# Sliding-window attention pipelined across head pairs: four-deep weight and statistics rings, scores issued three blocks ahead, values and gates carried into the next unit

A Trainium2 kernel in raw Bass, reviewed for correctness before it was run.

## The reference

~~~python
import jax, jax.numpy as jnp
from jax import lax
import numpy as np
D_MODEL = 1024
BATCH = 1
SEQ = 1024
DEPTH = 2
CHUNK = 64
N_META = 16
HEAD_DIM = 64
SB_HEADS = D_MODEL // 2 // HEAD_DIM
SWA_Q_HEADS = D_MODEL // 2 // HEAD_DIM
SWA_KV_HEADS = SWA_Q_HEADS // 4
SWA_GROUP = SWA_Q_HEADS // SWA_KV_HEADS
SWA_WINDOW = 128
WINDOW_CHUNKS = SWA_WINDOW // CHUNK
SB_BLOCK = 128
ROPE_THETA = 10000.0
NORM_EPS = 1e-6
SB_WIDTH = SB_HEADS * HEAD_DIM
SWA_Q_WIDTH = SWA_Q_HEADS * HEAD_DIM
SWA_KV_WIDTH = SWA_KV_HEADS * HEAD_DIM
D_MIX = SB_WIDTH + SWA_Q_WIDTH
D_IN = 4 * SB_WIDTH + 2 * SWA_Q_WIDTH + 2 * SWA_KV_WIDTH
kernel_name = "hybrid_stickbreak_swa_sink_meta"
def rmsnorm(x, g):
    xf = x.astype(jnp.float32)
    y = xf * lax.rsqrt(jnp.mean(xf * xf, axis=-1, keepdims=True) + NORM_EPS)
    return (y * g.astype(jnp.float32)).astype(x.dtype)
def rope(x, pos):
    half = HEAD_DIM // 2
    inv = jnp.power(ROPE_THETA, -jnp.arange(half, dtype=jnp.float32) / half)
    ang = pos.astype(jnp.float32)[:, None] * inv[None, :]
    cos = jnp.cos(ang)[None, :, None, :]
    sin = jnp.sin(ang)[None, :, None, :]
    xf = x.astype(jnp.float32)
    x1, x2 = xf[..., :half], xf[..., half:]
    return jnp.concatenate([x1 * cos - x2 * sin, x2 * cos + x1 * sin], axis=-1).astype(x.dtype)
def stick_breaking_attention(q, k, v):
    B, L = q.shape[0], q.shape[1]
    S = L - N_META
    scale = HEAD_DIM ** -0.5
    qf = q.astype(jnp.float32) * scale
    kf = k.astype(jnp.float32)
    vf = v.astype(jnp.float32)
    def block(q_start, nq):
        nk = q_start + nq
        z = jnp.einsum('bqhd,bkhd->bhqk', qf[:, q_start:nk], kf[:, :nk])
        t = q_start + jnp.arange(nq)
        s = jnp.arange(nk)
        causal = s[None, :] < t[:, None]
        log_beta = jax.nn.log_sigmoid(z)
        log_1m = jnp.where(causal, log_beta - z, 0.0)
        tail = lax.cumsum(log_1m, axis=3, reverse=True) - log_1m
        a = jnp.where(causal, jnp.exp(log_beta + tail), 0.0)
        return jnp.einsum('bhqk,bkhd->bqhd', a, vf[:, :nk])
    outs = [block(0, N_META)]
    outs += [block(N_META + i * SB_BLOCK, SB_BLOCK) for i in range(S // SB_BLOCK)]
    return jnp.concatenate(outs, axis=1).reshape(B, L, SB_WIDTH)
def _softmax_with_sink(logits, sink):
    sink_col = jnp.broadcast_to(sink, logits.shape[:-1] + (1,))
    return jax.nn.softmax(jnp.concatenate([logits, sink_col], axis=-1), axis=-1)[..., :-1]
def _band(xc):
    n = xc.shape[1]
    pad_tail = [(0, 0)] * (xc.ndim - 2)
    parts = [jnp.pad(xc, [(0, 0), (w, 0)] + pad_tail)[:, :n] for w in range(WINDOW_CHUNKS - 1, -1, -1)]
    return jnp.concatenate(parts, axis=2)
def sliding_window_gqa(q, k, v, sinks):
    B, L = q.shape[0], q.shape[1]
    S = L - N_META
    n = S // CHUNK
    scale = HEAD_DIM ** -0.5
    qf = q.astype(jnp.float32).reshape(B, L, SWA_KV_HEADS, SWA_GROUP, HEAD_DIM) * scale
    kf = k.astype(jnp.float32)
    vf = v.astype(jnp.float32)
    sink = sinks.astype(jnp.float32).reshape(SWA_KV_HEADS, SWA_GROUP)
    qm, qr = qf[:, :N_META], qf[:, N_META:]
    km, kr = kf[:, :N_META], kf[:, N_META:]
    vm, vr = vf[:, :N_META], vf[:, N_META:]
    s_mm = jnp.einsum('bqhgd,bkhd->bhgqk', qm, km)
    p_mm = _softmax_with_sink(s_mm, sink[None, :, :, None, None])
    o_m = jnp.einsum('bhgqk,bkhd->bqhgd', p_mm, vm)
    qc = qr.reshape(B, n, CHUNK, SWA_KV_HEADS, SWA_GROUP, HEAD_DIM)
    kb = _band(kr.reshape(B, n, CHUNK, SWA_KV_HEADS, HEAD_DIM))
    vb = _band(vr.reshape(B, n, CHUNK, SWA_KV_HEADS, HEAD_DIM))
    s_band = jnp.einsum('bnqhgd,bnkhd->bhgnqk', qc, kb)
    key_shift = WINDOW_CHUNKS - 1 - jnp.arange(WINDOW_CHUNKS * CHUNK) // CHUNK
    valid = jnp.arange(n)[:, None] >= key_shift[None, :]
    s_band = jnp.where(valid[:, None, :], s_band, -jnp.inf)
    s_meta = jnp.einsum('bnqhgd,bkhd->bhgnqk', qc, km)
    p = _softmax_with_sink(jnp.concatenate([s_meta, s_band], axis=-1),
                           sink[None, :, :, None, None, None])
    o_r = (jnp.einsum('bhgnqk,bkhd->bnqhgd', p[..., :N_META], vm)
           + jnp.einsum('bhgnqk,bnkhd->bnqhgd', p[..., N_META:], vb))
    o_r = o_r.reshape(B, S, SWA_KV_HEADS, SWA_GROUP, HEAD_DIM)
    return jnp.concatenate([o_m, o_r], axis=1).reshape(B, L, SWA_Q_WIDTH)
def hybrid_layer(h, pos, norm_g, w_in, w_out, sinks):
    B, L = h.shape[0], h.shape[1]
    u = rmsnorm(h, norm_g)
    proj = jnp.einsum('bld,de->ble', u, w_in)
    widths = [SB_WIDTH] * 4 + [SWA_Q_WIDTH, SWA_KV_WIDTH, SWA_KV_WIDTH, SWA_Q_WIDTH]
    splits = np.cumsum(widths)[:-1].tolist()
    sb_q, sb_k, sb_v, sb_g, sw_q, sw_k, sw_v, sw_g = jnp.split(proj, splits, axis=-1)
    sb_o = stick_breaking_attention(sb_q.reshape(B, L, SB_HEADS, HEAD_DIM),
                                    sb_k.reshape(B, L, SB_HEADS, HEAD_DIM),
                                    sb_v.reshape(B, L, SB_HEADS, HEAD_DIM))
    sb_o = sb_o * jax.nn.silu(sb_g.astype(jnp.float32))
    qr = rope(sw_q.reshape(B, L, SWA_Q_HEADS, HEAD_DIM), pos)
    kr = rope(sw_k.reshape(B, L, SWA_KV_HEADS, HEAD_DIM), pos)
    sw_o = sliding_window_gqa(qr, kr, sw_v.reshape(B, L, SWA_KV_HEADS, HEAD_DIM), sinks)
    sw_o = sw_o * jax.nn.silu(sw_g.astype(jnp.float32))
    mix = jnp.concatenate([sb_o, sw_o], axis=-1).astype(h.dtype)
    return h + jnp.einsum('ble,ed->bld', mix, w_out)
def setup_inputs(seed: int = 0) -> dict:
    key = jax.random.key(seed)
    ks = jax.random.split(key, 7)
    f32 = jnp.float32
    x = jax.random.normal(ks[0], (BATCH, SEQ, D_MODEL), f32)
    meta_tokens = jax.random.normal(ks[1], (N_META, D_MODEL), f32)
    norm_g = 1.0 + 0.02 * jax.random.normal(ks[2], (DEPTH, D_MODEL), f32)
    w_in = jax.random.normal(ks[3], (DEPTH, D_MODEL, D_IN), f32) * D_MODEL ** -0.5
    w_out = jax.random.normal(ks[4], (DEPTH, D_MIX, D_MODEL), f32) * D_MIX ** -0.5
    sinks = 0.5 * jax.random.normal(ks[5], (DEPTH, SWA_Q_HEADS), f32)
    final_norm_g = 1.0 + 0.02 * jax.random.normal(ks[6], (D_MODEL,), f32)
    return {"x": x, "meta_tokens": meta_tokens, "norm_g": norm_g, "w_in": w_in,
            "w_out": w_out, "sinks": sinks, "final_norm_g": final_norm_g}
def reference(x, meta_tokens, norm_g, w_in, w_out, sinks, final_norm_g):
    B = x.shape[0]
    meta = jnp.broadcast_to(meta_tokens.astype(x.dtype)[None], (B, N_META, D_MODEL))
    h = jnp.concatenate([meta, x], axis=1)
    pos = jnp.arange(h.shape[1], dtype=jnp.int32)
    for l in range(DEPTH):
        h = hybrid_layer(h, pos, norm_g[l], w_in[l], w_out[l], sinks[l])
    return rmsnorm(h, final_norm_g)[:, N_META:]
_drawn_inputs = setup_inputs
def setup_inputs(seed=0):
    import zlib
    import numpy as np
    out = dict(_drawn_inputs(seed))
    spreads = {}
    factors = {'norm_g': 4.528, 'sinks': 64.0, 'final_norm_g': 7.493}
    for name, (base, spread) in spreads.items():
        noise = np.random.default_rng([zlib.crc32(name.encode()), seed]).standard_normal(out[name].shape)
        drawn = base * np.exp(spread * noise) if base else spread * noise
        out[name] = __import__('jax').numpy.asarray(drawn.astype(out[name].dtype))
    for name, factor in factors.items():
        out[name] = (out[name] * factor).astype(out[name].dtype)
    return out
~~~

## The kernel before

This version passed the check below.

Parts that the change does not touch are left out, as marked.

~~~python
from contextlib import ExitStack
import numpy as np
import concourse.bass as bass
from concourse import mybir
F32 = mybir.dt.float32
F32R = mybir.dt.float32r
BF16 = mybir.dt.bfloat16
ACT = mybir.ActivationFunctionType
ALU = mybir.AluOpType
AX = mybir.AxisListType
DEPTH, D, SEQ, META = 2, 1024, 1024, 16
L = META + SEQ
HD = 64
PAIRS = 4
KT = D // 128
BLOCKS = 1 + SEQ // 128
DIN = 3328
SCALE = HD ** -0.5
EPS = 1e-6
MASKED = -1e30
CHUNKS = [(0, 352), (352, 344), (696, 344)]
CMAX = 352
IN_TILES = DIN // 128
TILES = IN_TILES + KT
Z_RING, T_RING, PT_RING, O_RING = 2, 2, 5, 2
def q_start(b):
    return 0 if b == 0 else META + 128 * (b - 1)
def n_queries(b):
    return META if b == 0 else 128
def key_segments(b):
    nk = META + 128 * b
    n = -(-nk // 512)
    step = -(-nk // (8 * n)) * 8
    cuts = list(range(0, nk, step)) + [nk]
    return [(cuts[i], cuts[i + 1]) for i in reversed(range(len(cuts) - 1))]
def tile_order():
    order = []
    for p in range(PAIRS):
        order += [("v", p, 1024 + 128 * p), ("q", p, 128 * p), ("k", p, 512 + 128 * p), ("g", p, 1536 + 128 * p)]
    order += [("sk", 0, 2560), ("sv", 0, 2688), ("sq", 0, 2048)]
    for s in range(PAIRS):
        order += ([("sq", s + 1, 2048 + 64 * (s + 1))] if s + 1 < PAIRS else []) + [("sg", s, 2816 + 64 * s)]
    return order
ORDER = tile_order()
TILE_OF = {(kind, p): j for j, (kind, p, _) in enumerate(ORDER)}
WEIGHT = dict(Z=1.0, T=0.6, T_meta=0.4, AV=0.6, AV_meta=0.4, SZ=1.0, SD=0.3, ST=0.7, SAV=0.5)
OUT_ORDER = [0, 2, 1, 3, 4, 5, 6, 7]
def layer_steps():
    def proj(kind, p):
        j = TILE_OF[kind, p]
        return [[("proj", j, c)] for c in range(2)] + [[("proj", j, 2)] + ([("split_w", j + 2)] if j + 2 < TILES else [])]
    def sb_unit(p):
        v, q, k, g = (proj(kind, p) for kind in "vqkg")
        v[2].append(("shift_v", p))
        q[0].append(("turn_v", p, 0))
        q[1] += [("turn_v", p, 1), ("turn_v", p, 2)]
        return v + q + k + g
    def swa_start():
        k, v, q = proj("sk", 0), proj("sv", 0), proj("sq", 0)
        v[0].insert(0, ("rope_k",))
        q[0] += [("turn_sv", 0), ("turn_sv", 1)]
        q[1] += [("turn_sv", 2), ("turn_sv", 3), ("turn_sv", 4)]
        return k + v + q + [[("rope_q", 0)]]
    def swa_unit(s):
        g = proj("sg", s)
        if s + 1 == PAIRS:
            return g + [[("split_mix", e)] for e in range(KT - 1)]
        g[0].append(("rope_q", s + 1))
        return proj("sq", s + 1) + g
    def lagged(turn, value):
        for step in value:
            waiting.append(step)
        return turn + [waiting.pop(0) for _ in range(len(waiting) - len(value))]
    def sb_attention(p):
        scores = [[("Z", p, b, i) for i in range(len(key_segments(b)))] for b in range(BLOCKS)]
        out = scores[0] + scores[1]
        for b in range(BLOCKS):
            for n in range(-(-b // 4)):
                tiles = tuple(range(1 + 4 * n, min(5 + 4 * n, b + 1)))
                out += lagged([("T", p, b, 0, tiles), ("T", p, b, 1, tiles)], [("AV", p, b, tiles, n == 0)])
            out += lagged([("T_meta", p, b)], [("AV_meta", p, b)])
            if b + 2 < BLOCKS:
                out += scores[b + 2]
        return [(WEIGHT[step[0]], step) for step in out + lagged([], [])]
    def swa_attention(s):
        out = [("SZ", s, 0), ("SZ", s, 1), ("SD", s, 0)]
        for b in range(BLOCKS):
            out += lagged([("ST", s, b)], [("SAV", s, b)])
            out += [("SD", s, b + 1)] if b + 1 < BLOCKS else []
            out += [("SZ", s, b + 2)] if b + 2 < BLOCKS else []
        return [(WEIGHT[step[0]], step) for step in out + lagged([], [])]
    def merge(weighted, fill):
        total, at, n, out = sum(w for w, _ in weighted), 0.0, 0, []
        for w, step in weighted:
            out.append(step)
            at += w
            while n < len(fill) and (n + 0.5) * total <= at * len(fill):
                out += fill[n]
                n += 1
        for rest in fill[n:]:
            out += rest
        return out
    waiting = []
    flat = lambda tasks: [step for task in tasks for step in task]
    steps = [("split_w", 0), ("split_w", 1)] + [("norm", c) for c in range(3)] + flat(sb_unit(0))
    for p in range(PAIRS):
        fill = sb_unit(p + 1) if p + 1 < PAIRS else swa_start()
        steps += merge(sb_attention(p), fill)
    for s in range(PAIRS):
        steps += merge(swa_attention(s), swa_unit(s)) + [("gate", s)]
    steps.append(("split_mix", KT - 1))
    for t in range(KT):
        steps += flat(proj_out(t))
    return steps
def proj_out(i):
    j = IN_TILES + i
    return [[("proj", j, c)] for c in range(2)] + [[("proj", j, 2)] + ([("split_w", j + 2)] if j + 2 < TILES else [])]
STEPS = layer_steps()
def ring_uses():
    proj, z, turn, pt, av = {}, {}, {}, {}, {}
    np_, nz, nt, npt, nav = 0, 0, 0, 0, 0
    pt_left = {}
    proj_read, turn_read, pt_filled = [], [], []
    rotated, copies, v_parts = 0, 0, 0
    for step in STEPS:
        kind = step[0]
        if kind in ("norm", "proj"):
            proj[step] = np_
            np_ += 1
            if kind == "norm":
                proj_read.append(("norm_read", step[1] + 1))
            elif step[1] >= IN_TILES:
                proj_read.append(("h_ready", 3 * (step[1] - IN_TILES) + step[2] + 1))
            else:
                tile, p, _ = ORDER[step[1]]
                e = p + PAIRS if tile == "sg" else p
                name = "g_in" if tile in ("g", "sg") else tile + "_in"
                proj_read.append((name, 3 * e + step[2] + 1))
        elif kind in ("rope_k", "rope_q"):
            proj[step] = np_
# ... lines 141 to 143 left out
        elif kind == "Z":
            z[step] = nz
            nz += 2
        elif kind == "SZ":
            z[step] = nz
            nz += 1
        elif kind in ("T", "T_meta", "ST", "turn_v", "turn_sv"):
            turn[step] = nt
            nt += 1
            if kind in ("turn_v", "turn_sv"):
                v_parts += 2 if step == ("turn_sv", 4) else 1
                turn_read.append(("v_turned", v_parts))
            else:
                copies += 2 if kind == "ST" and step[2] else 1
                turn_read.append(("pt_in", copies))
                pt_filled.append(copies)
            if kind in ("T", "T_meta", "ST"):
                key = (kind, step[1], step[2], step[4] if kind == "T" else None)
                pt[key + ((step[3],) if kind == "T" else (0,))] = npt
                npt += 1
        elif kind in ("AV", "AV_meta", "SAV"):
            av[step] = nav
            if kind == "AV":
                for h in range(2):
                    pt_left[pt[("T", step[1], step[2], step[3], h)]] = nav
            else:
                pt_left[pt[("T_meta" if kind == "AV_meta" else "ST", step[1], step[2], None, 0)]] = nav
            nav += 1
    totals = dict(proj=np_, z=nz, turn=nt, pt=copies, av=nav, rot=rotated)
    return proj, z, turn, pt, av, pt_left, proj_read, turn_read, pt_filled, totals
(PROJ_AT, Z_AT, TURN_AT, PT_AT, AV_AT, PT_LEFT, PROJ_READ, TURN_READ, PT_FILLED,
 PER_LAYER) = ring_uses()
LAST_TURN = {}
for step_ in STEPS:
    if step_[0] == "T_meta":
        LAST_TURN[step_[1] * BLOCKS + step_[2]] = TURN_AT[step_]
    if step_[0] == "ST":
        LAST_TURN[(PAIRS + step_[1]) * BLOCKS + step_[2]] = TURN_AT[step_]
SCANS = 2 * sum(len(key_segments(b)) for b in range(BLOCKS))
def swa_columns(b):
    if b == 0:
        return 0, META, META
# ... lines 186 to 188 left out
V_A, V_META, V_B = 0, 8, 18
DVE_LINKS = 1 + 4 * 3 + (1 + PAIRS) + 4 * PAIRS * BLOCKS
# ... lines 191 to 204 left out
def build(nc, x, meta, params, w_in, w_out, final_g, ident_d, rot_d, rope_d, stick_d, window_d, out, h_spill):
    with ExitStack() as ctx:
        def sb(name, shape, dt=F32):
            return ctx.enter_context(nc.sbuf_tensor(name, shape, dt))
        def sem(name):
            return ctx.enter_context(nc.semaphore(name))
        X = sb("X", [128, KT, L])
        UH, UL = sb("UH", [128, KT, L], F32R), sb("UL", [128, KT, L], F32R)
        mix = sb("mix", [128, KT, L])
        w_raw = sb("w_raw", [128, 2, KT, 128])
        WH, WL = sb("WH", [128, 2, KT, 128], F32R), sb("WL", [128, 2, KT, 128], F32R)
        vT = sb("vT", [128, L + 1])
        dvT = sb("dvT", [128, L])
        kv_pad = sb("kv_pad", [128, 2, L])
        Vn = sb("Vn", [128, 25, 128])
        PT = sb("PT", [128, PT_RING, 512])
        v_end = sb("v_end", [128, 2, BLOCKS])
        ident, rot, ones = sb("ident", [128, 128]), sb("rot", [128, 128]), sb("ones", [128, 128])
        identb = sb("identb", [128, 128], BF16)
        cosT, sinT = sb("cosT", [128, L]), sb("sinT", [128, L])
        stick = sb("stick", [128, 512])
        windowb = sb("windowb", [128, 704], BF16)
        par = sb("par", [128, 16])
        nsink = sb("nsink", [128, 8])
        nrm = PT[:, 0:4, 0:CMAX]
        small = sb("small", [128, 2, 16])
        gfin = w_raw[:, 0, :, :].rearrange("p k n -> p (k n)")
        eps = sb("eps", [128, 1])
        psum = ctx.enter_context(nc.psum_tensor("psum", [128, 8, 512], F32))
        banks = [psum[:, i, :] for i in range(8)]
        proj_bank, z_bank, t_bank, o_bank = banks[0:2], psum[:, 2:4, :], banks[4:6], banks[6:8]
        n = PER_LAYER
        ident_in, consts_in, window_in = sem("ident_in"), sem("consts_in"), sem("window_in")
        gfin_in = sem("gfin_in")
        x_in = [sem(f"x_in{i}") for i in range(BLOCKS)]
        consts_made = sem("consts_made")
        in_turned, in_copied_a, in_copied_v = sem("in_turned"), sem("in_copied_a"), sem("in_copied_v")
        out_turned, out_squared, out_root = sem("out_turned"), sem("out_squared"), sem("out_root")
        out_ready, out_stored = sem("out_ready"), sem("out_stored")
        par_in = Tally(sem("par_in"), 16)
        w_landed = [Tally(sem(f"w_landed{i}"), landed(TILES - 2 + i)) for i in range(2)]
# ... lines 246 to 260 left out
        sk_roped, sq_roped = Tally(sem("sk_roped"), 2), Tally(sem("sq_roped"), PAIRS)
        turned = Tally(sem("turned"), n["turn"])
        v_turned = Tally(sem("v_turned"), 3 * PAIRS + 6)
        z_full, z_read = Tally(sem("z_full"), n["z"]), Tally(sem("z_read"), n["z"])
# ... lines 265 to 269 left out
        peaked = Tally(sem("peaked"), PAIRS * BLOCKS)
        sink_exp = Tally(sem("sink_exp"), PAIRS * BLOCKS)
        weighed = Tally(sem("weighed"), PAIRS * BLOCKS)
        mh_made, ml_made = Tally(sem("mh_made"), KT), Tally(sem("ml_made"), KT)
        dve_order = sem("dve_order")
        passed_sp, passed_pe = sem("passed_sp"), sem("passed_pe")
        readers = dict(norm_read=norm_read, rot_read=rot_read, h_ready=h_ready, q_in=q_in, k_in=k_in, v_in=v_in,
                       g_in=g_in, sk_in=sk_in, sv_in=sv_in, sq_in=sq_in, v_turned=v_turned, pt_in=pt_in)
        def w_parts(l, j):
            raw = w_raw[:, j % 2, :, :]
            if j < IN_TILES:
                kind, _, c = ORDER[j]
                if kind in ("sq", "sg"):
                    return [(raw[:, :, 64 * i:64 * i + 64],
                             w_in[bass.ds(l, 1), :, c + 256 * i:c + 256 * i + 64].rearrange("a (k p) n -> p (a k) n", p=128))
                            for i in range(2)]
                return [(raw, w_in[bass.ds(l, 1), :, c:c + 128].rearrange("a (k p) n -> p (a k) n", p=128))]
            c = OUT_ORDER[j - IN_TILES] * 128
            w = w_out[bass.ds(l, 1), :, c:c + 128]
            return [(raw[:, 0:PAIRS, :], w[:, 0:512, :].rearrange("a (k p) n -> p (a k) n", p=128))] + [
                (raw[64 * i:64 * i + 64, PAIRS:KT, :],
                 w[:, 512 + 256 * i:768 + 256 * i, :].rearrange("a (k p) n -> p (a k) n", p=64)) for i in range(2)]
        def weights(p, b, h):
            return X[:, 4 + 2 * ((p * BLOCKS + b) % 2) + h, :]
        def chunk_uses(c):
            return slice(CHUNKS[c][0], CHUNKS[c][0] + CHUNKS[c][1])
        block = ctx.enter_context(nc.Block())
        @block.sync
        def _(sp):
            sp.dma_start(ident[:], ident_d).then_inc(ident_in, 16)
            for b in range(BLOCKS):
                if b == 0:
                    sp.dma_start(dvT[0:META, 0:D], meta).then_inc(x_in[b], 16)
                else:
                    sp.dma_start(mix[:, b - 1, 0:D], x[128 * (b - 1):128 * b, :]).then_inc(x_in[b], 16)
            sp.dma_start(rot[:], rot_d).then_inc(consts_in, 16)
            sp.dma_start(cosT[:], rope_d[0]).then_inc(consts_in, 16)
            sp.dma_start(sinT[:], rope_d[1]).then_inc(consts_in, 16)
            sp.dma_start(stick[:], stick_d).then_inc(consts_in, 16)
            with sp.Fori(0, DEPTH) as l:
# ... lines 310 to 320 left out
                spilled.wait(sp, l, 16)
                z_full.wait(sp, l, Z_AT["SZ", PAIRS - 1, 0])
                sp.sem_inc(passed_sp, 1)
                gated.wait(sp, l, PAIRS - 1)
                sp.sem_inc(passed_sp, 1)
                for t in OUT_ORDER[:2]:
                    sp.dma_start(X[:, t, :], h_spill[:, t, :]).then_inc(h_back[t].sem, 16)
                turned.wait(sp, l, n["turn"])
                sp.sem_inc(passed_sp, 1)
                av_done.wait(sp, l, n["av"])
# ... lines 331 to 344 left out
        def _(pe):
# ... lines 346 to 361 left out
            with pe.Fori(0, DEPTH) as l:
# ... lines 363 to 399 left out
                def turn_v(step):
# ... lines 401 to 406 left out
                    else:
                        for i in range(4):
                            a = META + 128 * (4 * part + i)
                            ins = pe.transpose(bank[:, 128 * i:128 * i + 128], dvT[:, a:a + 128], ident[:])
                    ins.then_inc(turned.sem, 1)
                def turn_sv(step):
                    part = step[1]
# ... lines 414 to 425 left out
                    else:
                        ins = pe.transpose(bank[0:META, 0:128], vT[:, 1:1 + META], ident[:])
                    ins.then_inc(turned.sem, 1)
                def rope(step, raw, ready, k):
                    use = PROJ_AT[step]
# ... lines 431 to 449 left out
                def turn_weights(step):
# ... lines 451 to 453 left out
                    for i, t in enumerate(tiles):
                        a = META + 128 * (t - 1)
                        ins = pe.transpose(bank[:, i * nq:(i + 1) * nq], weights(p, b, h)[:, a:a + 128], ident[:])
                    ins.then_inc(turned.sem, 1)
                def turn_meta_weights(step):
                    _, p, b = step
# ... lines 460 to 462 left out
                    for h in range(2):
                        ins = pe.transpose(bank[0:META, h * nq:(h + 1) * nq], weights(p, b, h)[0:nq, 0:META],
                                           ident[0:nq, 0:nq])
                    ins.then_inc(turned.sem, 1)
                def o_slot(g):
                    if g >= O_RING:
                        o_done.wait(pe, l, g - O_RING + 1)
                    return o_bank[g % O_RING]
                def stick_values(step):
# ... lines 472 to 476 left out
                    for i, t in enumerate(tiles):
                        for h in range(2):
                            ins = pe.matmul(o[64 * h:64 * h + 64, 0:nq], Vn[:, 9 * (p % 2) + t, 64 * h:64 * h + 64],
                                            PT[:, slots[h] % PT_RING, i * nq:(i + 1) * nq],
                                            start=(first and i == 0), stop=False)
                    ins.then_inc(av_done.sem, 1)
                def stick_meta_values(step):
                    _, p, b = step
                    v_turned.wait(pe, l, 3 * p + 3)
                    slot = PT_AT[("T_meta", p, b, None, 0)]
                    pt_in.wait(pe, l, PT_FILLED[slot])
                    o, nq = o_slot(p * BLOCKS + b), n_queries(b)
# ... lines 489 to 492 left out
                def window_scores(step):
                    _, s, b = step
                    sq_roped.wait(pe, l, s + 1)
                    sk_roped.wait(pe, l, 2)
                    use, nq, w = Z_AT[step], n_queries(b), swa_columns(b)[2]
                    band = q_start(b) - (64 if b > 1 else 0)
                    z_read.wait(pe, l, use - Z_RING + 1)
# ... lines 500 to 502 left out
                        pe.matmul(z, identb[:], windowb[:, 0:2 * w] if b == 1 else windowb[:, 288:288 + 2 * w],
                                  start=True, stop=False)
                    for h in range(2):
                        if b > 0:
                            pe.matmul(z[0:nq, h * w:(h + 1) * w - META], q, kv_pad[:, h, band:band + w - META],
                                      start=False, stop=False)
                        ins = pe.matmul(z[0:nq, (h + 1) * w - META:(h + 1) * w], q, kv_pad[:, h, 0:META],
                                        start=(b == 0), stop=(b == 0 or h == 1))
                    ins.then_inc(z_full.sem, 1)
                def window_turn(step):
                    _, s, b = step
                    weighed.wait(pe, l, s * BLOCKS + b + 1)
                    bank, nq, (wa, wb, w) = turn_slot(TURN_AT[step]), n_queries(b), swa_columns(b)
                    pe.sem_inc(passed_pe, 1)
                    for h in range(2):
                        P = weights(PAIRS + s, b, h)
                        if wa:
                            pe.transpose(bank[:, h * nq:(h + 1) * nq], P[0:nq, 0:128], ident[0:nq, 0:nq])
                        ins = pe.transpose(bank[0:wb, 256 + h * nq:256 + (h + 1) * nq], P[0:nq, wa:w], ident[0:nq, 0:nq])
                    ins.then_inc(turned.sem, 1)
                def window_values(step):
                    _, s, b = step
                    v_turned.wait(pe, l, 3 * PAIRS + 6)
                    slot = PT_AT[("ST", s, b, None, 0)]
                    pt_in.wait(pe, l, PT_FILLED[slot])
                    o, nq, (wa, wb, w) = o_slot((PAIRS + s) * BLOCKS + b), n_queries(b), swa_columns(b)
                    kv = [slice(0, 64), slice(64, 128)]
                    rest = V_META if b < 2 else V_B + b - 2
                    if wa:
                        for h in range(2):
                            pe.matmul(o[64 * h:64 * h + 64, 0:nq], Vn[:, V_A + b - 1, kv[h]],
# ... lines 534 to 539 left out
                for step in STEPS:
# ... lines 541 to 556 left out
                    elif kind == "T":
                        turn_weights(step)
                    elif kind == "T_meta":
                        turn_meta_weights(step)
                    elif kind == "AV":
                        stick_values(step)
                    elif kind == "AV_meta":
                        stick_meta_values(step)
                    elif kind == "SZ":
                        window_scores(step)
                    elif kind == "ST":
                        window_turn(step)
                    elif kind == "SAV":
                        window_values(step)
            h_ready.wait(pe, DEPTH, 0)
# ... lines 572 to 581 left out
        def _(act):
# ... lines 583 to 589 left out
            with act.Fori(0, DEPTH) as l:
# ... lines 591 to 598 left out
                def norm_root(step):
# ... lines 600 to 604 left out
                    act.activation(nrm[:, 0, 0:width], proj_bank[PROJ_AT[step] % 2][:, 0:width], ACT.Sqrt,
                                   scale=1.0 / D, bias=eps[:, 0:1]).then_inc(rooted.sem, 1)
                def norm_high(c):
                    u_scaled.wait(act, l, KT * (c + 1))
                    act.activation(UH[:, :, chunk_uses(c)], mix[:, :, chunk_uses(c)], ACT.Copy)\
                        .then_inc(uh_made.sem, 1)
                def project(step):
# ... lines 612 to 620 left out
                    if kind == "v":
                        if c == 0 and p > 0:
                            v_shifted.wait(act, l, 2 * p)
                        ins = act.activation(vT[:, 1 + CHUNKS[c][0]:1 + CHUNKS[c][0] + width], src, ACT.Copy)
# ... lines 625 to 636 left out
                    elif kind == "sg":
                        if c == 0:
                            z_full.wait(act, l, Z_AT["SZ", 0, 0])
                            if p >= 2:
                                gated.wait(act, l, p - 1)
                        ins = act.activation(X[:, 2 + p % 2, chunk_uses(c)], src, ACT.Tanh, scale=0.5)
                        ins.then_inc(g_act.sem, 1)
                        return
# ... lines 645 to 652 left out
                    elif kind == "sq":
                        before = ("Z", PAIRS - 1, 0, 0) if p == 0 else ("SZ", 0, 0) if p == 1 else ("SZ", p - 1, 0)
                        z_full.wait(act, l, Z_AT[before])
                        ins = act.activation(X[:, p % 2, chunk_uses(c)], src, ACT.Copy)
                        ins.then_inc(sq_in.sem, 1)
                def turn_v(step):
                    _, p, part = step
                    use = TURN_AT[step]
                    turned.wait(act, l, use + 1)
                    if p >= 2:
                        av_done.wait(act, l, AV_AT["AV_meta", p - 2, BLOCKS - 1] + 1)
                    base = 9 * (p % 2)
                    if part == 2:
# ... lines 666 to 670 left out
                def turn_sv(step):
                    part = step[1]
                    use = TURN_AT[step]
                    bank = t_bank[use % T_RING]
                    turned.wait(act, l, use + 1)
                    if part == 0:
                        av_done.wait(act, l, AV_AT["AV_meta", PAIRS - 2, BLOCKS - 1] + 1)
                    if part < 2:
                        ins = act.activation(Vn[:, V_A + 4 * part:V_A + 4 * part + 4, :],
# ... lines 680 to 689 left out
                def stick_scores(step):
                    _, p, b, i = step
                    g = p * BLOCKS + b
                    if i == 0 and g >= 2:
                        turned.wait(act, l, LAST_TURN[g - 2] + 1)
                    elif g == 0:
                        spilled.wait(act, l, 16)
                    use, (lo, hi) = Z_AT[step], key_segments(b)[i]
                    for h in range(2):
                        z_full.wait(act, l, use + h + 1)
                        act.activation(weights(p, b, h)[0:n_queries(b), lo:hi], z_bank[0:n_queries(b), h, 0:hi - lo],
                                       ACT.Sigmoid, scale=-SCALE).then_inc(z_read.sem, 1)
                def copy_turned(step, key, parts):
                    use, slot = TURN_AT[step], PT_AT[key]
                    turned.wait(act, l, use + 1)
                    if slot >= PT_RING:
                        av_done.wait(act, l, PT_LEFT[slot - PT_RING] + 1)
                    for rows, a, width in parts:
                        act.activation(PT[0:rows, slot % PT_RING, a:a + width],
                                       t_bank[use % T_RING][0:rows, a:a + width], ACT.Copy).then_inc(pt_in.sem, 1)
                def window_scores(step):
                    _, s, b = step
                    g = (PAIRS + s) * BLOCKS + b
                    turned.wait(act, l, LAST_TURN[g - 2] + 1)
                    peaked.wait(act, l, s * BLOCKS + b + 1)
                    use, nq, w = Z_AT[step], n_queries(b), swa_columns(b)[2]
                    par_ = g % 2
                    act.activation(small[0:nq, par_, 6:8], small[0:nq, par_, 4:6], ACT.Exp).then_inc(sink_exp.sem, 1)
                    for h in range(2):
                        ins = act.activation(weights(PAIRS + s, b, h)[0:nq, 0:w],
                                             z_bank[0:nq, use % Z_RING, h * w:(h + 1) * w], ACT.Exp,
                                             bias=small[0:nq, par_, 2 + h:3 + h], scale=SCALE,
                                             accum_out=small[0:nq, par_, 8 + h:9 + h])
                    ins.then_inc(z_read.sem, 1)
                def split_mix(e):
                    if e == 0:
                        proj_full.wait(act, l, PROJ_AT["proj", IN_TILES - 1, 2] + 1)
                    o_done.wait(act, l, (e + 1) * BLOCKS)
                    if e >= PAIRS:
                        gated.wait(act, l, e - PAIRS + 1)
                    act.activation(UH[:, e, :], mix[:, e, :], ACT.Copy).then_inc(mh_made.sem, 1)
                for step in STEPS:
                    kind = step[0]
                    if kind == "norm":
                        norm(step)
                        if step[1] == 2:
                            for c in range(3):
                                norm_root(("norm", c))
# ... lines 738 to 747 left out
                    elif kind == "T":
                        _, p, b, h, tiles = step
                        copy_turned(step, ("T", p, b, tiles, h), [(128, 0, len(tiles) * n_queries(b))])
                    elif kind == "T_meta":
                        _, p, b = step
                        copy_turned(step, ("T_meta", p, b, None, 0), [(META, 0, 2 * n_queries(b))])
                    elif kind == "SZ":
                        window_scores(step)
                    elif kind == "ST":
                        _, s, b = step
                        nq, (wa, wb, w) = n_queries(b), swa_columns(b)
                        parts = ([(128, 0, 2 * nq)] if wa else []) + [(wb, 256, 2 * nq)]
                        copy_turned(step, ("ST", s, b, None, 0), parts)
                    elif kind == "split_mix":
                        split_mix(step[1])
            for i in range(BLOCKS - 1):
                for half in range(2):
                    act.wait_ge(out_turned, 2 * i + half + 1)
                    act.activation(UH[:, i, 512 * half:512 * half + 512], banks[2 * (i % 4) + half][:, :], ACT.Square,
                                   accum_out=nrm[:, 0, 2 * i + half:2 * i + half + 1]).then_inc(out_squared, 1)
                if i % 4 == 3:
                    n4 = i // 4
# ... lines 770 to 773 left out
        def _(dve):
# ... lines 775 to 790 left out
            with dve.Fori(0, DEPTH) as l:
# ... lines 792 to 825 left out
                def project(step):
# ... lines 827 to 845 left out
                    elif kind in ("g", "sg"):
                        e = p if kind == "g" else PAIRS + p
                        done = 3 * e + c + 1
                        g_act.wait(dve, l, done)
                        gate = mix[:, e, chunk_uses(c)] if kind == "g" else X[:, 2 + p % 2, chunk_uses(c)]
                        if kind == "g":
                            ins = dve.tensor_tensor(gate, src, gate, ALU.mult)
                        else:
                            ins = dve.scalar_tensor_tensor(out=gate, in0=gate, scalar=1.0, in1=src,
                                                           op0=ALU.add, op1=ALU.mult)
                        ins.then_inc(g_in.sem, 1)
                def shift_v(p):
                    v_in.wait(dve, l, 3 * p + 3)
                    if p:
                        turned.wait(dve, l, TURN_AT["turn_v", p - 1, 2] + 1)
                    if p >= 2:
                        o_done.wait(dve, l, (p - 1) * BLOCKS)
# ... lines 863 to 865 left out
                def rope(step, raw, ready, k, outs, done):
                    ready.wait(dve, l, k)
                    turned.wait(dve, l, TURN_AT["turn_v", PAIRS - 1, 2] + 1)
                    use = PROJ_AT[step]
                    for c in range(3):
# ... lines 871 to 877 left out
                def stick_scan(step):
                    _, p, b, i = step
                    use, nq, (lo, hi) = Z_AT[step], n_queries(b), key_segments(b)[i]
                    for h in range(2):
                        z_read.wait(dve, l, use + h + 1)
                        P = weights(p, b, h)
# ... lines 884 to 890 left out
                            ins = dve.tensor_tensor_scan(down, down, down, P[0:nq, hi:hi + 1], ALU.mult, ALU.bypass)
                        ins.then_inc(scanned.sem, 1)
                def stick_out(step):
                    _, p, b = step
                    g, nq = p * BLOCKS + b, n_queries(b)
                    av_done.wait(dve, l, AV_AT[step] + 1)
                    g_in.wait(dve, l, 3 * p + 3)
                    v_shifted.wait(dve, l, 2 * p + 2)
                    o = o_bank[g % O_RING][:, 0:nq]
                    gated = mix[:, p, q_start(b):q_start(b) + nq]
                    dve.scalar_tensor_tensor(out=gated, in0=o, scalar=v_end[:, p % 2, b:b + 1], in1=gated,
                                             op0=ALU.add, op1=ALU.mult).then_inc(o_done.sem, 1)
                def window_peak(step):
                    _, s, b = step
                    use, nq, w = Z_AT[step], n_queries(b), swa_columns(b)[2]
                    m = small[0:nq, ((PAIRS + s) * BLOCKS + b) % 2, :]
                    sink = nsink[0:nq, s:s + PAIRS + 1:PAIRS]
                    z_full.wait(dve, l, use + 1)
                    scores = z_bank[0:nq, use % Z_RING, 0:2 * w].rearrange("q (h k) -> q h k", h=2)
                    link(dve.tensor_reduce(m[:, 0:2], scores, AX.X, ALU.max))
                    link(dve.scalar_tensor_tensor(out=m[:, 2:4], in0=m[:, 0:2], scalar=-SCALE, in1=sink,
                                                  op0=ALU.mult, op1=ALU.min))
                    dve.tensor_tensor(m[:, 4:6], m[:, 2:4], sink, ALU.subtract).then_inc(peaked.sem, 1)
                def window_weigh(step):
                    _, s, b = step
                    nq, w = n_queries(b), swa_columns(b)[2]
                    par_ = ((PAIRS + s) * BLOCKS + b) % 2
                    m = small[0:nq, par_, :]
                    sink_exp.wait(dve, l, s * BLOCKS + b + 1)
                    z_read.wait(dve, l, Z_AT["SZ", s, b] + 1)
                    link(dve.tensor_tensor(m[:, 10:12], m[:, 6:8], m[:, 8:10], ALU.add))
                    link(dve.reciprocal(m[:, 12:14], m[:, 10:12]))
                    P = X[0:nq, 4 + 2 * par_:6 + 2 * par_, 0:w]
                    dve.tensor_tensor(P, P, m[:, 12:14].unsqueeze(2).to_broadcast([nq, 2, w]), ALU.mult)\
                        .then_inc(weighed.sem, 1)
                def window_out(step):
                    _, s, b = step
                    g, nq = (PAIRS + s) * BLOCKS + b, n_queries(b)
                    av_done.wait(dve, l, AV_AT[step] + 1)
                    o = o_bank[g % O_RING][:, 0:nq]
                    dve.tensor_copy(mix[:, PAIRS + s, q_start(b):q_start(b) + nq], o).then_inc(o_done.sem, 1)
                def gate_window(s):
                    g_in.wait(dve, l, 3 * (PAIRS + s) + 3)
                    o_done.wait(dve, l, (PAIRS + s + 1) * BLOCKS)
                    o = mix[:, PAIRS + s, :]
                    dve.scalar_tensor_tensor(out=o, in0=o, scalar=0.5, in1=X[:, 2 + s % 2, :],
                                             op0=ALU.mult, op1=ALU.mult).then_inc(gated.sem, 1)
                def split_mix(e):
# ... lines 939 to 944 left out
                for step in STEPS:
# ... lines 946 to 965 left out
                    elif kind == "Z":
                        stick_scan(step)
                    elif kind == "AV_meta":
                        stick_out(step)
                    elif kind == "SZ":
                        window_peak(step)
                    elif kind == "SD":
                        window_weigh(step)
                    elif kind == "SAV":
                        window_out(step)
                    elif kind == "gate":
                        gate_window(step[1])
                    elif kind == "split_mix":
# ... lines 979 to 1023 left out
def kernel(x, meta_tokens, norm_g, w_in, w_out, sinks, final_norm_g):
# ... lines 1025 to 1029 left out
    rope_tables = np.stack([np.tile(np.cos(ang), (4, 1)), np.tile(np.sin(ang), (4, 1))]).astype(np.float32)
# ... lines 1031 to 1053 left out
    aps = [nc.dram_tensor("in_" + k, a.shape, F32, kind="ExternalInput").ap() for k, a in arrays.items()]
    out = nc.dram_tensor("out", (SEQ, D), F32, kind="ExternalOutput").ap()
    spill = nc.dram_tensor("h_spill", (128, KT, L), F32, kind="Internal").ap()
# ... lines 1057 to 1060 left out
~~~

## The change

The change keeps the engines busy across the boundaries between attention units. The last value product of a unit is no longer flushed; it follows the first transpose of the next unit, and the sliding-window scores run three blocks ahead and the normalisation two, across head pairs. To hold the extra blocks in flight, the softmax weights use a ring of four, two half-rows in each of two pairs of X rows, and `small` grows to four slots. Each pair's gate but the last moves into the next pair's first block, after its last output.

~~~diff
--- before.py
+++ after.py
@@ -22,8 +22,9 @@
 CMAX = 352
 IN_TILES = DIN // 128
 TILES = IN_TILES + KT
 Z_RING, T_RING, PT_RING, O_RING = 2, 2, 5, 2
+P_RING = 4
 def q_start(b):
     return 0 if b == 0 else META + 128 * (b - 1)
 def n_queries(b):
     return META if b == 0 else 128
@@ -42,9 +43,9 @@
         order += ([("sq", s + 1, 2048 + 64 * (s + 1))] if s + 1 < PAIRS else []) + [("sg", s, 2816 + 64 * s)]
     return order
 ORDER = tile_order()
 TILE_OF = {(kind, p): j for j, (kind, p, _) in enumerate(ORDER)}
-WEIGHT = dict(Z=1.0, T=0.6, T_meta=0.4, AV=0.6, AV_meta=0.4, SZ=1.0, SD=0.3, ST=0.7, SAV=0.5)
+WEIGHT = dict(Z=1.0, T=0.6, T_meta=0.4, AV=0.6, AV_meta=0.4, SZ=1.0, SD=0.3, ST=0.7, SAV=0.5, gate=0.0)
 OUT_ORDER = [0, 2, 1, 3, 4, 5, 6, 7]
 def layer_steps():
     def proj(kind, p):
         j = TILE_OF[kind, p]
@@ -80,16 +81,25 @@
                 out += lagged([("T", p, b, 0, tiles), ("T", p, b, 1, tiles)], [("AV", p, b, tiles, n == 0)])
             out += lagged([("T_meta", p, b)], [("AV_meta", p, b)])
             if b + 2 < BLOCKS:
                 out += scores[b + 2]
-        return [(WEIGHT[step[0]], step) for step in out + lagged([], [])]
+        return [(WEIGHT[step[0]], step) for step in out]
     def swa_attention(s):
-        out = [("SZ", s, 0), ("SZ", s, 1), ("SD", s, 0)]
+        out = []
+        if s == 0:
+            out += [("SZ", 0, 0), ("SZ", 0, 1), ("SD", 0, 0), ("SZ", 0, 2), ("SD", 0, 1)]
         for b in range(BLOCKS):
+            n = s * BLOCKS + b
+            if n + 3 < PAIRS * BLOCKS:
+                out.append(("SZ",) + divmod(n + 3, BLOCKS))
             out += lagged([("ST", s, b)], [("SAV", s, b)])
-            out += [("SD", s, b + 1)] if b + 1 < BLOCKS else []
-            out += [("SZ", s, b + 2)] if b + 2 < BLOCKS else []
-        return [(WEIGHT[step[0]], step) for step in out + lagged([], [])]
+            if b == 0 and s:
+                out.append(("gate", s - 1))
+            if n + 2 < PAIRS * BLOCKS:
+                out.append(("SD",) + divmod(n + 2, BLOCKS))
+        if s + 1 == PAIRS:
+            out += lagged([], []) + [("gate", s)]
+        return [(WEIGHT[step[0]], step) for step in out]
     def merge(weighted, fill):
         total, at, n, out = sum(w for w, _ in weighted), 0.0, 0, []
         for w, step in weighted:
             out.append(step)
@@ -106,9 +116,9 @@
     for p in range(PAIRS):
         fill = sb_unit(p + 1) if p + 1 < PAIRS else swa_start()
         steps += merge(sb_attention(p), fill)
     for s in range(PAIRS):
-        steps += merge(swa_attention(s), swa_unit(s)) + [("gate", s)]
+        steps += merge(swa_attention(s), swa_unit(s))
     steps.append(("split_mix", KT - 1))
     for t in range(KT):
         steps += flat(proj_out(t))
     return steps
@@ -226,9 +236,9 @@
         windowb = sb("windowb", [128, 704], BF16)
         par = sb("par", [128, 16])
         nsink = sb("nsink", [128, 8])
         nrm = PT[:, 0:4, 0:CMAX]
-        small = sb("small", [128, 2, 16])
+        small = sb("small", [128, P_RING, 16])
         gfin = w_raw[:, 0, :, :].rearrange("p k n -> p (k n)")
         eps = sb("eps", [128, 1])
         psum = ctx.enter_context(nc.psum_tensor("psum", [128, 8, 512], F32))
         banks = [psum[:, i, :] for i in range(8)]
@@ -290,8 +300,12 @@
                 (raw[64 * i:64 * i + 64, PAIRS:KT, :],
                  w[:, 512 + 256 * i:768 + 256 * i, :].rearrange("a (k p) n -> p (a k) n", p=64)) for i in range(2)]
         def weights(p, b, h):
             return X[:, 4 + 2 * ((p * BLOCKS + b) % 2) + h, :]
+        def window_weights(s, b):
+            turn, w = (s * BLOCKS + b) % P_RING, swa_columns(b)[2]
+            start = turn // 2 * (L // 2)
+            return X[:, 4 + 2 * (turn % 2):6 + 2 * (turn % 2), start:start + w]
         def chunk_uses(c):
             return slice(CHUNKS[c][0], CHUNKS[c][0] + CHUNKS[c][1])
         block = ctx.enter_context(nc.Block())
         @block.sync
@@ -514,9 +528,9 @@
                     weighed.wait(pe, l, s * BLOCKS + b + 1)
                     bank, nq, (wa, wb, w) = turn_slot(TURN_AT[step]), n_queries(b), swa_columns(b)
                     pe.sem_inc(passed_pe, 1)
                     for h in range(2):
-                        P = weights(PAIRS + s, b, h)
+                        P = window_weights(s, b)[:, h, :]
                         if wa:
                             pe.transpose(bank[:, h * nq:(h + 1) * nq], P[0:nq, 0:128], ident[0:nq, 0:nq])
                         ins = pe.transpose(bank[0:wb, 256 + h * nq:256 + (h + 1) * nq], P[0:nq, wa:w], ident[0:nq, 0:nq])
                     ins.then_inc(turned.sem, 1)
@@ -708,19 +722,18 @@
                         act.activation(PT[0:rows, slot % PT_RING, a:a + width],
                                        t_bank[use % T_RING][0:rows, a:a + width], ACT.Copy).then_inc(pt_in.sem, 1)
                 def window_scores(step):
                     _, s, b = step
-                    g = (PAIRS + s) * BLOCKS + b
-                    turned.wait(act, l, LAST_TURN[g - 2] + 1)
+                    turned.wait(act, l, LAST_TURN[(PAIRS + s) * BLOCKS + b - (2 if s == 0 and b < 2 else P_RING)] + 1)
                     peaked.wait(act, l, s * BLOCKS + b + 1)
                     use, nq, w = Z_AT[step], n_queries(b), swa_columns(b)[2]
-                    par_ = g % 2
-                    act.activation(small[0:nq, par_, 6:8], small[0:nq, par_, 4:6], ACT.Exp).then_inc(sink_exp.sem, 1)
+                    m = small[0:nq, (s * BLOCKS + b) % P_RING, :]
+                    act.activation(m[:, 6:8], m[:, 4:6], ACT.Exp).then_inc(sink_exp.sem, 1)
                     for h in range(2):
-                        ins = act.activation(weights(PAIRS + s, b, h)[0:nq, 0:w],
+                        ins = act.activation(window_weights(s, b)[0:nq, h, :],
                                              z_bank[0:nq, use % Z_RING, h * w:(h + 1) * w], ACT.Exp,
-                                             bias=small[0:nq, par_, 2 + h:3 + h], scale=SCALE,
-                                             accum_out=small[0:nq, par_, 8 + h:9 + h])
+                                             bias=m[:, 2 + h:3 + h], scale=SCALE,
+                                             accum_out=m[:, 8 + h:9 + h])
                     ins.then_inc(z_read.sem, 1)
                 def split_mix(e):
                     if e == 0:
                         proj_full.wait(act, l, PROJ_AT["proj", IN_TILES - 1, 2] + 1)
@@ -902,9 +915,9 @@
                                              op0=ALU.add, op1=ALU.mult).then_inc(o_done.sem, 1)
                 def window_peak(step):
                     _, s, b = step
                     use, nq, w = Z_AT[step], n_queries(b), swa_columns(b)[2]
-                    m = small[0:nq, ((PAIRS + s) * BLOCKS + b) % 2, :]
+                    m = small[0:nq, (s * BLOCKS + b) % P_RING, :]
                     sink = nsink[0:nq, s:s + PAIRS + 1:PAIRS]
                     z_full.wait(dve, l, use + 1)
                     scores = z_bank[0:nq, use % Z_RING, 0:2 * w].rearrange("q (h k) -> q h k", h=2)
                     link(dve.tensor_reduce(m[:, 0:2], scores, AX.X, ALU.max))
@@ -913,15 +926,14 @@
                     dve.tensor_tensor(m[:, 4:6], m[:, 2:4], sink, ALU.subtract).then_inc(peaked.sem, 1)
                 def window_weigh(step):
                     _, s, b = step
                     nq, w = n_queries(b), swa_columns(b)[2]
-                    par_ = ((PAIRS + s) * BLOCKS + b) % 2
-                    m = small[0:nq, par_, :]
+                    m = small[0:nq, (s * BLOCKS + b) % P_RING, :]
                     sink_exp.wait(dve, l, s * BLOCKS + b + 1)
                     z_read.wait(dve, l, Z_AT["SZ", s, b] + 1)
                     link(dve.tensor_tensor(m[:, 10:12], m[:, 6:8], m[:, 8:10], ALU.add))
                     link(dve.reciprocal(m[:, 12:14], m[:, 10:12]))
-                    P = X[0:nq, 4 + 2 * par_:6 + 2 * par_, 0:w]
+                    P = window_weights(s, b)[0:nq]
                     dve.tensor_tensor(P, P, m[:, 12:14].unsqueeze(2).to_broadcast([nq, 2, w]), ALU.mult)\
                         .then_inc(weighed.sem, 1)
                 def window_out(step):
                     _, s, b = step
~~~

## The check

The check is the build for the chip, then a run in the instruction-level simulator with its race detector on. The run must end, and the outputs must be finite and agree with the reference within bounds. The ways it can end:

A. it passes
B. a data race: two accesses to the same memory (SBUF, PSUM or DRAM) that nothing orders, a PSUM bank conflict among them
C. a semaphore race: a wait that different increments can meet, or an increment or clear that is not ordered with a wait and can change what the wait sees
D. deadlock or hang: instructions wait on each other for ever, whether the build finds the cycle, the simulator stops, or the run times out
E. NaN or inf turns up in an output or on the way
F. wrong values: finite, but they differ from the reference by more than the check allows
G. a read of memory that was never written or still holds another tile's data, or an access out of bounds
H. the build refuses the kernel: no space, an operand or instruction that the hardware rules do not allow, or a check of the builder such as low-precision accumulation
I. the chip stops the program with an error

## The review, before the run

PE, ACT, DVE and Pool walk one list, `STEPS`. A wait is safe from deadlock if the step it names stands earlier in that list. The main work is to check this for every moved step.

**Order of the window steps.**
- Unit 0 opens SZ0, SZ1, SD0, SZ2, SD1. Block n then emits SZ(n+3), ST(n), the previous value step and SD(n+2).
- This gives 36 SZ and 36 SD, in sequence. The counts behind `peaked`, `sink_exp` and `weighed`, and `DVE_LINKS`, are unchanged.

**Scores of the next pair before its rope (least trusted).**
- SZ(s+1,0) now sits in unit s at b=6, and PE waits `sq_roped.wait(pe, l, s + 1)` there.
- rope_q(s+1) rides in fill task 3 of 6, placed once `at` reaches 3.5/6 of the total.
- Unit 0: the total is 26.0, so the task lands at 15.17 or later; SZ(1,0) starts at 18.5.
- Units 1 and 2: the total is 22.5 and the threshold 13.125, reached after the SZ of b=5 (13.5). SZ(s+1,0) starts at 15.0. The order holds, by less than one block.

**Weight ring.**
- `window_weights` gives slots 0 and 2 the two halves of X[4:6], and slots 1 and 3 the halves of X[6:8]. The start is 0 or 520 and w is at most 208, so halves do not meet.
- ACT writes block n after ST(n-4), by `LAST_TURN[... P_RING]`. ST(n-4) stands one block before SZ(n).
- First uses: n=0 and n=2 wait for g=34, the last stick user of X[4:6]. n=1 and n=3 wait for g=35, the last of X[6:8].
- A footprint taken as one flat span would make the halves seem to overlap. The existing paired 64-column DMAs into `w_raw` interleave in the same way and already pass.

**`small` ring.** SD(n) waits `z_read` for block n and precedes SZ(n+4) on DVE, so ACT has read the slot before the peak rewrites it. ACT's writes for n+4 follow ST(n), hence `weighed`.

**PSUM.**
- z banks: PE waits `use - Z_RING + 1` reads. ACT reads only after `peaked`, so `z_read` also covers DVE's reduce, and no two engines share a bank. The Trainium skill's PSUM page makes that an error even for two reads.
- T and PT rings come from `STEPS`. At most four PT slots are outstanding out of five.
- o ring: outputs keep their g order, so the `o_done` counts hold.

**Removed flush in the stick units.**
- AV_meta(p-1,8) now follows T_meta(p,0), at weight 2.8 or less.
- shift_v(p+1) rewrites the same `v_end` half and waits `o_done` for that output. It is task 2 of 12, at about 9.1 of 43.8, so it comes later on DVE.
- turn_v(p+1) and turn_sv(0) wait for AV_meta(p-1,8) and AV_meta(2,8), both earlier. AV_meta(3,8) uses Vn 9..17, which turn_sv does not write.

**Gates.**
- gate(s-1) follows the popped SAV(s-1,8), so `o_done` can be met on DVE itself.
- sg(2) needs gate(0) and sg(3) needs gate(1); both stand earlier.
- split_mix(6) needs gate(2), emitted at b=0 of unit 3; the task comes at 95% of that unit. split_mix(7) follows gate(3).
- SP's `gated.wait(sp, l, PAIRS - 1)` still covers the last read of X[2].

**q rows.** sq(p) waits for all SZ(p-2), because the z order is still pair-major. X[0] is reloaded only after all SZ(2).

**Semaphores.** Each compute semaphore that the change reorders is still raised by a single engine, in order.

**Space and shapes.**
- `small` grows by 128 bytes per partition. The declared tensors total about 211.4 kB, against the roughly 208 KiB (212,992 bytes) in the Trainium skill's SBUF page.
- `window_weights(s, b)[0:nq]` is [nq, 2, w] and matches the broadcast. Partial indexing already appears in `rope_d[0]`.

**Numerics.** Operations and operands are the same; only order and addresses change. New slots are written before they are read.

What remains is hidden code that might use the upper halves of X[4:8] as scratch; rope's wait on turn_v points to `dvT` instead.

A 89%, B 4%, C 1%, D 3%, E 0.5%, F 1%, G 0.5%, H 1%, I 0%

Forecast: A

## The result

The version passed the check.

## Which parts matter

Each of these was run through the same check:

- the change without its part at lines 46 to 91 (from `WEIGHT = dict(Z=1.0, T=0.6, T_meta=0.4, AV=0.6, AV_meta=0.4, SZ=1.0, S`) of the kernel before: deadlocked ("DeadlockException: Deadlock detected! / simulate(): machine quiescent with 11 timeline(s) still parked — deadlock: /   core 0 I-11497: parked on SemWait { wait: SyncWait { sync_type: semaphore, id: 148, ant_name: Some("g_act"), wait_mode: sem_ge_reg, wait_value: None, wait_reg: Some("DVE_tmp_11494") }, receive_overhead_ns: 7 }")
- the change without its part at lines 712 to 906 (from `g = (PAIRS + s) * BLOCKS + b`) of the kernel before: read memory that it had not written, or went out of bounds ("RuntimeError: Attempt to read data for sbuf tensor small (id: 29) accessed memory that's uninitialized")

## Why

The race-checked run ended and the outputs agreed. The two runs with a part left out decide two places; the rest is read from the code.

**Gates.** `layer_steps` no longer appends `[("gate", s)]`, so `swa_attention` must supply every gate. The run without lines 46 to 91 kept the old `swa_attention` with that removal, so no gate step was left.

It deadlocked; the printed waiter is on `g_act`. In list order, sg(0) and sg(1) wait for no gate. At the first chunk of sg(2), ACT waits `gated.wait(act, l, p - 1)`, value 1, before the activation that raises `g_act`. In the same step DVE waits `g_act.wait(dve, l, done)`. So DVE waits for ACT, and ACT for an increment that no step makes. That this is the parked wait is read from the code: one of eleven waiters is printed, without its count.

In the full change gate(0) stands in unit 1 and gate(1) in unit 2, ahead of sg(2) and sg(3). Each follows the popped SAV(s-1,8), whose `o_done` DVE raises itself.

**One index for the ring.** Without lines 712 to 906 the check stopped on uninitialised `small`. Peaks and scores then use slot g % 2, while `window_weigh` uses `(s * BLOCKS + b) % P_RING`. As 36 is even, blocks 0 and 1 agree. Block 2 writes slot 0 and is weighed from slot 2, which nothing wrote. The full change moves PE, ACT and DVE together.

**Depth of the weights.** Block n puts SZ(n+3) before ST(n), so blocks n to n+3 are live at once: exactly four. ACT writes block n after `LAST_TURN[... P_RING]`, and its own list already holds the copy of ST(n-4), which waits for the same transposes. For blocks 0 and 1 the 2 in that expression names stick blocks 34 and 35, the last users of X[4:6] and X[6:8]. The halves start at 0 and 520 with w at most 208.

Fewer weight slots under this order would let scores land on weights not yet transposed, or make ACT wait for a later step (not run). `small` needs less: SD(n+1) precedes SZ(n+3), so by list position two slots look enough in this order if all users agreed (not run).

**Scores ahead of the rope.** PE waits `sq_roped.wait(pe, l, s + 1)` at SZ(s+1,0), in block 6 of unit s. rope_q(s+1) is due at weight 15.17 of 26.0 in unit 0 and lands after the ST of block 4, at 15.2, where that SZ starts at 18.5. In units 1 and 2 it lands after the SZ of block 5, at 13.5, against 15.0. With the rope after that SZ, PE would wait for a rope that itself needs PE later in the list: a deadlock (not run).

**The removed flush.** AV_meta(p-1,8) now follows T_meta(p,0), at weight 2.8. The `shift_v` of pair p+1 rewrites the same `v_end` half and waits `o_done.wait(dve, l, (p - 1) * BLOCKS)`, where p is its own pair, so the count covers that output. It stands at about 9.1 of 43.8, after the `stick_out` that raises the count. In reverse, DVE would wait for itself (not run).

**PSUM.** ACT waits `peaked` before it reads z, so its read of a block does not meet DVE's reduce of that block. PE's `use - Z_RING + 1` waits on ACT's read.

The evidence does not settle how close the merge weights are to failing, whether each wait is needed, or what the omitted lines add.

## On a chip

The pass shows one ordering of the engines in a simulator; it gives no speed, so whether the deeper prefetch pays is open. By the Trainium skill's page on PSUM, a collision of any two engines in one bank and quadrant is an error on the chip, reads against reads included. The `z_full`, `peaked` and `z_read` waits in the lines shown order those accesses for the window scores in the z banks, but no chip run is shown.

## The review in hindsight

The forecast was right. The step that decided it was to turn the question whether the named step stands earlier in the list into weights: 15.17 against 18.5 for rope_q(1) in unit 0, 13.125 against 15.0 in units 1 and 2, and 2.8 against 9.1 for the carried AV_meta and `shift_v`. A pass could not have been argued from the waits alone, because those positions come from `merge`.

The gate section listed waiters beside the gate they need ("sg(2) needs gate(0) and sg(3) needs gate(1)"). The run without the new `swa_attention` shows that the gates must be in the list: with no gate step, the check deadlocks. The review's first-use counts for the weight ring also agree with the code.

The ring sections treated four slots as the depth for `small` and for the weights alike. They did not separate them: in this order the weights hold four live blocks at once, while `small` holds two; the second run broke something else, the slot number that all users of `small` must share. The conclusion is unaffected.

## What to carry to other kernels

When a step moves in a list that several engines walk, look up every wait that names its semaphore, and check that the step is still in the list and stands before each waiter. Leaving the gates out of the list here ended in a deadlock that was reported on a different semaphore. When a ring changes depth, change the slot number in every writer and reader together, and recheck the waits that guard the reuse of a slot: here a mismatch agrees for the first two blocks and reads unwritten memory at the third.
